# A change to a kernel

A Trainium2 kernel in raw Bass. Each change is traced through the code before it is run; then its result is given, and at the end why.

## The inputs

From the reference program:

~~~python
D_MODEL = 1024
BATCH = 1
SEQ = 512
DEPTH = 2
A_WIDTH = D_MODEL // 2
A_GROUPS = 4
A_GROUP_DIM = A_WIDTH // A_GROUPS
A_CHUNK = 128
HEAD_DIM = 64
B_HEADS = (D_MODEL // 2) // HEAD_DIM
B_KV_HEADS = 2
B_HPG = B_HEADS // B_KV_HEADS
B_WIDTH = B_HEADS * HEAD_DIM
KV_WIDTH = B_KV_HEADS * HEAD_DIM
N_BRANCH = 3
L_CMP = 32
STRIDE_CMP = 16
L_SEL = 64
N_SEL = 16
WINDOW = 256
QBLK = 128
SPLIT_SIZES = (A_WIDTH, A_WIDTH, B_WIDTH, KV_WIDTH, KV_WIDTH, KV_WIDTH, KV_WIDTH, KV_WIDTH, KV_WIDTH, B_HEADS * N_BRANCH)
IN_WIDTH = sum(SPLIT_SIZES)
POOL_WINDOWS = (2, 4, 8, 16)
POOL_GROUPS = 4
POOL_GROUP_DIM = D_MODEL // POOL_GROUPS
N_EXPERT_GROUPS = 4
EXPERTS_PER_GROUP = 8
D_EXPERT = 256
TOP_K_EXPERTS = 2
N_EVEN = (DEPTH + 1) // 2
N_ODD = DEPTH // 2
EPS = 1e-6
NEG_INF = -1e30
FORCE_SCORE = 1e4
kernel_name = 'hybrid_gmlp_nsa_pool_hmoe'
_drawn_inputs = setup_inputs
def setup_inputs(seed: int = 0) -> dict:
    key = jax.random.key(seed)
    keys = iter(jax.random.split(key, 32))
    def nrm(shape, scale):
        return jax.random.normal(next(keys), shape, jnp.float32) * scale
    def gain(shape, noise=0.05):
        return 1.0 + noise * jax.random.normal(next(keys), shape, jnp.float32)
    E, O, L = N_EVEN, N_ODD, DEPTH
    NG, EPG, F = N_EXPERT_GROUPS, EXPERTS_PER_GROUP, D_EXPERT
    return {
        'x': nrm((BATCH, SEQ, D_MODEL), 1.0),
        'mix_norm_even': gain((E, D_MODEL)),
        'w_in': nrm((E, D_MODEL, IN_WIDTH), D_MODEL ** -0.5),
        'a_v_gain': gain((E, A_GROUPS, A_GROUP_DIM)),
        'a_w_s': nrm((E, A_GROUPS, A_CHUNK, A_CHUNK), 0.5 * A_CHUNK ** -0.5),
        'a_b_s': gain((E, A_GROUPS, A_CHUNK), 0.1),
        'q_gain': gain((E, HEAD_DIM)),
        'k_gain': gain((E, N_BRANCH, HEAD_DIM)),
        'cmp_pe': nrm((E, L_CMP, HEAD_DIM), 0.5),
        'w_cmp_k': nrm((E, L_CMP, HEAD_DIM, HEAD_DIM), (L_CMP * HEAD_DIM) ** -0.5),
        'w_cmp_v': nrm((E, L_CMP, HEAD_DIM, HEAD_DIM), (L_CMP * HEAD_DIM) ** -0.5),
        'w_out': nrm((E, D_MODEL, D_MODEL), D_MODEL ** -0.5),
        'mix_norm_odd': gain((O, D_MODEL)),
        'w_pool': nrm((O, POOL_GROUPS, POOL_GROUP_DIM, POOL_GROUP_DIM), POOL_GROUP_DIM ** -0.5),
        'b_pool': nrm((O, POOL_GROUPS, POOL_GROUP_DIM), 0.01),
        'pool_scale': gain((O, D_MODEL), 0.1),
        'ffn_norm': gain((L, D_MODEL)),
        'w_router_group': nrm((L, D_MODEL, NG), D_MODEL ** -0.5),
        'b_router_group': nrm((L, NG), 0.01),
        'w_router_expert': nrm((L, D_MODEL, NG, EPG), D_MODEL ** -0.5),
        'b_router_expert': nrm((L, NG, EPG), 0.01),
        'w_exp_gate': nrm((L, NG, EPG, D_MODEL, F), D_MODEL ** -0.5),
        'w_exp_up': nrm((L, NG, EPG, D_MODEL, F), D_MODEL ** -0.5),
        'w_exp_down': nrm((L, NG, EPG, F, D_MODEL), F ** -0.5),
    }
def setup_inputs(seed=0):
    import zlib
    import numpy as np
    out = dict(_drawn_inputs(seed))
    spreads = {}
    factors = {'a_v_gain': 3.126,
     'k_gain': 3.462,
     'b_pool': 4.148,
     'b_router_group': 3.554,
     'b_router_expert': 2.988}
    for name, (base, spread) in spreads.items():
        noise = np.random.default_rng([zlib.crc32(name.encode()), seed]).standard_normal(out[name].shape)
        drawn = base * np.exp(spread * noise) if base else spread * noise
        out[name] = __import__('jax').numpy.asarray(drawn.astype(out[name].dtype))
    for name, factor in factors.items():
        out[name] = (out[name] * factor).astype(out[name].dtype)
    return out
~~~

## The kernel

This version passes the check below. Parts that the changes do not touch are left out, as marked.

~~~python
import concourse.bass as bass
from concourse import mybir
from contextlib import ExitStack
F32 = mybir.dt.float32
BF16 = mybir.dt.bfloat16
I32 = mybir.dt.int32
ALU = mybir.AluOpType
ACT = mybir.ActivationFunctionType
AX = mybir.AxisListType.X
P = 128
D = 1024
SEQ = 512
NB = SEQ // P
KD = D // P
# ... lines 15 to 17 left out
NH = 8
# ... lines 19 to 28 left out
def build(nc, t):
    ctx = ExitStack()
    with ctx:
        def sb(name, cols, dt=F32, parts=P):
            return ctx.enter_context(nc.sbuf_tensor(name, [parts, cols], dt))
        def sem(name):
            return ctx.enter_context(nc.semaphore(name))
# ... lines 36 to 38 left out
        NORM = sb("norm", 2 * NB * D)
# ... lines 40 to 43 left out
        ident = sb("ident", P)
# ... lines 45 to 64 left out
        gains = sb("gains", 4 * KD)
        r_bias = sb("r_bias", LAYERS * 36)
        w_r = sb("w_r", KD * 36)
# ... lines 68 to 79 left out
        vstd = mix[:, 512:528]
        vrstd = mix[:, 528:544]
# ... lines 82 to 96 left out
        def bank(i):
            return ps[i // 2][:, i % 2, :]
# ... lines 99 to 102 left out
        xT = NORM[:, 4096:8192].rearrange("p (k t) -> p k t", k=KD)
        pooled = NORM[:, 4096:8192].rearrange("p (b k t) -> p b k t", b=NB, k=KD)
# ... lines 105 to 108 left out
        ws_raw = W1[:, 11264:11776].rearrange("p (g s) -> p g s", g=4)
        wsT = W1[:, 11776:12288].rearrange("p (g t) -> p g t", g=4)
        wout = W1[:, 0:8192].rearrange("p (k n) -> p k n", k=KD)
# ... lines 112 to 125 left out
        v_gain = W1[:, 11776:12288]
# ... lines 127 to 129 left out
        sc = NORM[:, 2048:3072].rearrange("p (b h n) -> p b h n", b=NB, h=NH)
        scT = NORM[:, 3072:4096].rearrange("p (g t) -> p g t", g=2)
        pcT = R[:, 5120:6144].rearrange("p (j t) -> p j t", j=8)
        xg = [TMP[:, s * 1024:(s + 1) * 1024] for s in range(2)]
        xgT = TMP[:, 2048:3072].rearrange("p (k t) -> p k t", k=KD)
# ... lines 135 to 137 left out
        rx = [x.rearrange("p (k t) -> p k t", k=KD) for x in xg]
# ... lines 139 to 150 left out
        wg_rows = t["w_exp_gate"].rearrange("l g e (p k) f -> (l g e) p (k f)", k=KD)
        wu_rows = t["w_exp_up"].rearrange("l g e (p k) f -> (l g e) p (k f)", k=KD)
        wd_rows = t["w_exp_down"].rearrange("l g e (p j) d -> (l g e) p (j d)", j=2)
        CH = [("q", 1024, 512), ("kc_vc_ks_vs", 1536, 512), ("kw_vw_gates", 2048, 280),
# ... lines 155 to 161 left out
        s_x = sems("x_loaded", NB)
        s_w = sems("win_loaded", len(CH))
        s_gain = sem("first_gain_loaded")
        s_small = sem("small_loaded")
# ... lines 166 to 172 stand in the diff
        s_sq = sem("norm_squares")
        s_ms = sem("norm_mean")
        s_sd = sem("norm_std")
        s_rs = sem("norm_rstd")
# ... lines 177 to 181 left out
        s_pe_ = sem("proj_evac")
# ... lines 183 to 187 left out
        s_vn = sem("v_normed")
        s_vg = sem("v_gained")
        s_mt = sem("mix_transposed")
        s_mta = sem("mix_evac_act")
        s_mtv = sem("mix_evac_dve")
# ... lines 193 to 203 left out
        s_c1 = sem("cmp_shifted")
# ... lines 205 to 207 left out
        s_c5 = sem("cmp_prob_evac")
        s_csr = sem("cmp_scoresT_read")
# ... lines 210 to 217 left out
        s_ob = sem("values_read")
        s_yt = sem("mixed_transposed")
        s_yv = sem("mixedT_dve")
# ... lines 221 to 285 left out
        SMALL = 16 * 14
# ... lines 287 to 290 left out
        def out_bank(b, half):
            return bank(7) if b < NB - 1 else bank(2 + half)
# ... lines 293 to 300 left out
        def half(l, i, h):
# ... lines 302 to 324 left out
        def load_router(eng, l):
            wr = w_r[:, :].rearrange("p (k c) -> p k c", k=KD)
            eng.dma_start(wr[:, :, 0:4], t["w_router_group"][l].rearrange("(p k) g -> p k g", k=KD))\
               .then_inc(s_wr, 16)
            eng.dma_start(wr[:, :, 4:36], t["w_router_expert"][l].rearrange("(p k) g e -> p k (g e)", k=KD))\
# ... lines 330 to 332 left out
        def _(sp):
            gn = [t["mix_norm_even"][0], t["ffn_norm"][0], t["mix_norm_odd"][0], t["ffn_norm"][1]]
            def load_gain(n):
# ... lines 336 to 338 left out
                return sp.dma_start(gain_v[:, n, :], gn[n].rearrange("(p k) -> p k", k=KD))
# ... lines 340 to 342 left out
            def load_win(ch):
                _, c0, n = CH[ch]
                dst = win[ch % 2][:, 0:KD * n].rearrange("p (k n) -> p k n", k=KD)
                src = t["w_in"][0].rearrange("(p k) n -> p k n", k=KD)[:, :, c0:c0 + n]
# ... lines 347 to 375 left out
            for n in (1, 2, 3):
                load_gain(n).then_inc(s_small, 16)
            rb = r_bias[:, :].rearrange("p (l c) -> p l c", l=LAYERS)
            sp.dma_start(rb[:, :, 0:4], t["b_router_group"].unsqueeze(0).to_broadcast([P, LAYERS, 4])).then_inc(s_small, 16)
            sp.dma_start(rb[:, :, 4:36], t["b_router_expert"].rearrange("l g e -> l (g e)").unsqueeze(0)
                          .to_broadcast([P, LAYERS, 32])).then_inc(s_small, 16)
            sp.dma_start(v_gain, t["a_v_gain"].rearrange("o g d -> o (g d)").to_broadcast([P, 512])).then_inc(s_small, 16)
            sp.dma_start(kc_gain[:, :], t["k_gain"][0, 0:1, :].to_broadcast([P, HD])).then_inc(s_small, 16)
            with nc.allow_non_contiguous_dma(reason="a few columns of small vectors"):
                for h in range(2):
                    r = slice(HD * h, HD * h + HD)
                    sp.dma_start(q_gain[r, :], t["q_gain"].rearrange("o d -> d o")).then_inc(s_small, 16)
                    sp.dma_start(k_gain[r, :], t["k_gain"][0, 1:3, :].rearrange("r d -> d r")).then_inc(s_small, 16)
                sp.dma_start(b_s[:, :], t["a_b_s"][0].rearrange("g t -> t g")).then_inc(s_small, 16)
                for h in range(2):
                    sp.dma_start(pe[HD * h:HD * h + HD, :], t["cmp_pe"][0].rearrange("l d -> d l")).then_inc(s_small, 16)
            load_router(sp, 0)
            sp.dma_start(ws_raw, t["a_w_s"][0].rearrange("g t s -> t g s")).then_inc(s_ws, 16)
# ... lines 394 to 406 left out
                            sp.dma_start(wcmp[64 * g:64 * g + 64, w], t[name][0].rearrange("l d e -> d l e"))\
                              .then_inc(s_wcmp, 16)
            sp.wait_ge(s_pj, 16)
# ... lines 410 to 416 stand in the diff
                n = 1 + 2 * l
                if l == 0:
                    sp.wait_ge(s_ob, NB)
                    sp.dma_start(w_pool.rearrange("p (g i) e -> p g i e", g=4),
# ... lines 421 to 440 left out
                for i in range(3, MAIN):
                    for h in range(2):
                        sp.wait_ge(s_gud, half(l, i - 3, h if i in HALVED else 1))
# ... lines 444 to 480 left out
                if l == 0:
# ... lines 482 to 484 left out
                    sp.wait_ge(s_gud, half(0, MAIN - 1, 1))
# ... lines 486 to 496 left out
        def _(pool):
            g = nc.gpsimd
            count = [0]
            def link(ins):
                count[0] += 1
                ins.then_inc(s_gp, 1)
                pool.wait_ge(s_gp, count[0])
# ... lines 504 to 508 left out
            g.memset(ident[:, :], 0.0)
# ... lines 510 to 516 left out
            select(ident[:, :], 1.0, 0, [[-1, P]], 1, ALU.not_equal)
            pool.sem_inc(s_const, 1)
            link(g.tensor_copy(identb[:, :], ident[:, :]))
# ... lines 520 to 536 left out
            pool.wait_ge(s_mean, 1)
            g.memset(cmp_in[0][:, :, 31:32], 0.0).then_inc(s_cz, 1)
            g.memset(cmp_in[1][:, :, 31:32], 0.0).then_inc(s_cz, 1)
# ... lines 540 to 549 stand in the diff
            def experts(l):
                def gather_rows(buf, index):
                    return pool.indirect_dma_start(
# ... lines 553 to 601 left out
            def gain_router(l):
                pool.wait_ge(s_wr, 32 * (l + 1))
                wr = w_r[:, :].rearrange("p (k c) -> p k c", k=KD)
                g.tensor_tensor(wr, wr, gain_v[:, 1 + 2 * l, :].unsqueeze(2).to_broadcast([P, KD, 36]), ALU.mult)\
                 .then_inc(s_wrg, 1)
            gain_router(0)
            pool.wait_ge(s_ob, NB)
# ... lines 609 to 619 left out
            for i, w in enumerate((2, 4, 8, 16)):
                for m in (band, band0):
                    select(m[:, i, :], 0.0, 0, [[1, P]], -1)
                    select(m[:, i, :], 0.0, w - 1, [[-1, P]], 1)
                    link(g.tensor_tensor(m[:, i, :], m[:, i, :], ident[:, :], ALU.subtract))
# ... lines 625 to 627 left out
            scale = pool_sc.rearrange("p (g e) -> p g e", g=4)
            for i in range(2):
                wv = w_pool.rearrange("p (g i) e -> p g i e", g=4)[:, :, i, :]
                g.tensor_tensor(wv, wv, scale, ALU.mult).then_inc(s_ps, 1)
# ... lines 632 to 640 left out
        def _(act):
            a = nc.scalar
            count = [0]
            def link(ins):
                count[0] += 1
                ins.then_inc(s_av, 1)
                act.wait_ge(s_av, count[0])
# ... lines 648 to 653 left out
            def norm0():
# ... lines 655 to 659 left out
                for b in (0, 2):
                    a.activation(xs[:, b, :], x3[:, b, :], ACT.Copy, scale=rstd[:, b:b + 1]).then_inc(s_xs[b], 1)
# ... lines 662 to 665 left out
            def rows(n, b):
# ... lines 667 to 671 left out
                a.activation(xs[:, b, :], x3[:, b, :], ACT.Copy,
                             scale=rstd[:, n * NB + b:n * NB + b + 1]).then_inc(s_xs[b], 1)
            def raw_out(l, b):
                act.wait_ge(s_rt, NB * l + b + 1)
                a.activation(rx[b % 2][:, 4:8, :], bank(raw_bank(l, b) + 1).rearrange("p (k t) -> p k t", k=4),
                             ACT.Copy).then_inc(s_rxa, 1)
            def pooled_out(b):
                act.wait_ge(s_pt2, b + 1)
                for k in range(4, 8):
                    ins = a.activation(pooled[:, b, k, :], bank(2 * (b % 2) + 1)[:, (k - 4) * P:(k - 3) * P], ACT.Copy,
                                       scale=gain_v[:, 2, k:k + 1])
# ... lines 683 to 687 left out
            def norm_evac(n):
                for b in range(NB):
                    act.wait_ge(s_tp, 2 * b + 2)
                    for k in range(4):
                        ins = a.activation(xT[:, 4 + k, b * P:(b + 1) * P],
                                           bank(2 * (b % 2) + 1)[:, k * P:(k + 1) * P], ACT.Copy,
                                           scale=gain_v[:, n, 4 + k:5 + k])
# ... lines 695 to 698 left out
            act.wait_ge(s_small, SMALL)
            link(a.activation(q_gain[:, :], q_gain[:, :], ACT.Copy, scale=HD ** -0.5))
            def proj_tile(ch, b):
# ... lines 702 to 704 left out
                if ch == 0:
                    a.activation(q[:, b, :].rearrange("p (i g d) -> p g i d", i=4, g=2),
                                 src.rearrange("p (g i d) -> p g i d", g=2, i=4), ACT.Copy).then_inc(s_pe_, 1)
                elif ch == 1:
                    a.activation(kv[:, b, 0:512], src, ACT.Copy).then_inc(s_pe_, 1)
                elif ch == 2:
                    a.activation(kv[:, b, 512:768], src[:, 0:256], ACT.Copy)
                    a.activation(gate[:, b * 24:(b + 1) * 24], src[:, 256:280], ACT.Exp, scale=-1.0).then_inc(s_pe_, 1)
                else:
                    a.activation(v[:, b, :], src, ACT.Gelu).then_inc(s_pe_, 1)
                    act.wait_ge(s_pe_, i + 1)
# ... lines 716 to 719 left out
            act.wait_ge(s_pe_, 12)
# ... lines 721 to 726 left out
            def q_out(i):
                act.wait_ge(s_mt, 3 + i)
                a.activation(qT[:, i, :], bank((0, 1, 3, 0)[i]), ACT.Copy, scale=q_gain[:, 0:1]).then_inc(s_mta, 1)
            def k_out(r):
                act.wait_ge(s_mt, 7 + r)
                a.activation(kT[:, r, :], bank((1, 3)[r]), ACT.Copy, scale=k_gain[:, r:r + 1]).then_inc(s_mta, 1)
            def gate_rows_out(b):
                act.wait_ge(s_pj, 17 + b)
                a.activation(u[:, b, :], bank(7), ACT.Copy).then_inc(s_pe_, 1)
# ... lines 736 to 749 left out
            a.activation(vstd[:, :], vsq[:, :], ACT.Sqrt).then_inc(s_std, 1)
            a.activation(early_out[:, 0:1], rstd[:, 0:1], ACT.Exp)
            act.wait_ge(s_cs, 1)
            a.activation(scT[:, 0, :], bank(5), ACT.Copy).then_inc(s_csr, 1)
# ... lines 754 to 762 left out
            def values_out(b):
                act.wait_ge(s_pv, b + 1)
                a.activation(xT[:, 4:8, b * P:(b + 1) * P], bank(6).rearrange("p (i t) -> p i t", i=4), ACT.Copy)\
                 .then_inc(s_ob, 1)
            def cmp_probs_out(j):
# ... lines 768 to 773 stand in the diff
            exps(0)
            exps(1)
            gate_rows_out(0)
            for n, un in enumerate(UNITS):
                nb = key_blocks(un)
                act.wait_ge(s_pt, n + 1)
                a.activation(pT[:, n % 2, 0:nb], ps[2][:, :, :].rearrange("p c n -> p (c n)")[:, 0:256 * nb]
# ... lines 781 to 804 stand in the diff
                a.activation(rt["expo"], rt["exin"], ACT.Exp).then_inc(s_r2, 1)
                load_table(ACT.Silu)
            def experts(l):
                n = 1 + 2 * l
                def slots_out():
                    for k in range(4):
                        ins = a.activation(xgT[:, k, :], bank(0)[:, k * P:(k + 1) * P], ACT.Copy,
                                           scale=gain_v[:, n, k:k + 1])
# ... lines 813 to 815 left out
                def hidden_out():
                    return a.activation(hidT, bank(3)[:, 0:2 * P].rearrange("p (j t) -> p j t", j=2), ACT.Copy)
                def rows_out(i):
# ... lines 819 to 823 left out
                    a.activation(ys[i % 2][:, 0:512], bank(4), ACT.Copy).then_inc(s_yr, 1)
                act.wait_ge(s_xp, pair(l, 0))
                slots_out().then_inc(s_xe, 1)
                for i in range(MAIN):
                    act.wait_ge(s_gud, half(l, i, 1))
# ... lines 829 to 838 left out
                    if i == 2:
                        act.wait_ge(s_pmt, l + 1)
                        a.activation(pair_mix, bank(6), ACT.Copy).then_inc(s_pmr, 1)
                    if i == OV:
# ... lines 843 to 845 left out
                        with act.Fori(1, OVER_PAIRS + 1) as j:
                            with act.If(n_over + 1 > j):
# ... lines 848 to 855 left out
                                a.activation(ys[0][:, 0:512], bank(4), ACT.Copy).then_inc(v_act[l], 1)
# ... lines 857 to 862 left out
                for h in range(2):
                    act.wait_ge(s_y, pair(l, MAIN - 1)) if h else act.wait_ge(s_lh, l + 1)
                    a.activation(ys[1][:, 512 * h:512 * h + 512], bank(4 + h), ACT.Copy).then_inc(s_ly, 1)
# ... lines 866 to 912 left out
        def _(dve):
            ve = nc.vector
            count = [0]
            def link(ins):
                count[0] += 1
                ins.then_inc(s_dv, 1)
                dve.wait_ge(s_dv, count[0])
            def tt(out, in0, in1, op):
                return ve.tensor_tensor(out, in0, in1, op)
            def bc(ap, axis, shape):
                return ap.unsqueeze(axis).to_broadcast(shape)
            def norm0():
# ... lines 925 to 927 left out
                ve.reciprocal(rstd[:, 0:NB], std[:, 0:NB]).then_inc(s_rs, 1)
# ... lines 929 to 935 left out
            def rroot(n, b):
                dve.wait_ge(s_sd, stat(n, b))
                c = slice(n * NB + b, n * NB + b + 1)
                ve.reciprocal(rstd[:, c], std[:, c]).then_inc(s_rs, 1)
# ... lines 940 to 943 left out
            def mixer_add(b, half):
                dve.wait_ge(s_op, 2 * b + half + 1)
                dst = x3[:, b, half * 512:half * 512 + 512]
                tt(dst, dst, out_bank(b, half), ALU.add).then_inc(s_x1, 1)
# ... lines 948 to 959 left out
            def pooled_out(b):
                dve.wait_ge(s_pt2, b + 1)
                tt(pooled[:, b, 0:4, :], bank(2 * (b % 2)).rearrange("p (k t) -> p k t", k=4),
                   bc(gain_v[:, 2, 0:4], 2, [P, 4, P]), ALU.mult).then_inc(s_p2v, 1)
# ... lines 964 to 968 left out
            def norm_evac(n):
                for b in range(NB):
                    dve.wait_ge(s_tp, 2 * b + 1)
                    tt(xT[:, 0:4, b * P:(b + 1) * P], bank(2 * (b % 2)).rearrange("p (k t) -> p k t", k=4),
                       bc(gain_v[:, n, 0:4], 2, [P, 4, P]), ALU.mult).then_inc(s_tv, 1)
# ... lines 974 to 976 left out
            dve.wait_ge(s_small, SMALL)
# ... lines 978 to 982 left out
            ve.reciprocal(gate[:, :], gate[:, :])
            dve.wait_ge(s_std, 1)
            link(ve.reciprocal(hrstd[:, :], hstd[:, :]))
            qv = q.rearrange("p b (h d) -> p b h d", d=HD)
            hv = hrstd[:, 0:32].rearrange("p (b h) -> p b h", b=NB)
            for b in range(NB):
                tt(qv[:, b], qv[:, b], bc(hv[:, b], 2, [P, NH, HD]), ALU.mult).then_inc(s_qk_n, 1)
            for r in range(2):
                c0 = 256 + 256 * r
                for b in range(NB):
                    kk = kv[:, b, c0:c0 + 128].rearrange("p (g d) -> p g d", g=2)
                    ks = hrstd[:, 32 + 8 * r + 2 * b:34 + 8 * r + 2 * b]
                    ins = tt(kk, kk, bc(ks, 2, [P, 2, HD]), ALU.mult)
                ins.then_inc(s_qk_n, 1)
            dve.wait_ge(s_cz, 2)
            for r in range(2):
                dve.wait_ge(s_mt, 1 + r)
                link(ve.tensor_copy(rawT[:, r, :], bank(r)))
                dve.sem_inc(s_mtv, 1)
                for half in range(2):
                    src = rawT[:, r, 16 * half:16 * half + 496].rearrange("p (n j) -> p j n", j=16)
                    ins = tt(cmp_in[r][:, 16 * half:16 * half + 16, 0:31], src,
                             bc(pe[:, 16 * half:16 * half + 16], 2, [P, 16, 31]), ALU.add)
                ins.then_inc(s_ci, 1)
            def v_sum(b):
# ... lines 1008 to 1016 stand in the diff
            link(ve.tensor_copy(kcn[0:HD, 0:HD], bank(2)[0:HD, 0:HD]))
            link(tt(kcsq[0:HD, :], kcn[0:HD, 0:HD], kcn[0:HD, 0:HD], ALU.mult))
            link(ve.tensor_reduce(csq[0:HD, 0:1], kcsq[0:HD, :], AX, ALU.add))
# ... lines 1020 to 1026 left out
            link(ve.reciprocal(csq[0:HD, 2:3], csq[0:HD, 1:2]))
# ... lines 1028 to 1036 left out
            c_add = cmp_add[:, :].rearrange("p (b n) -> p b n", b=NB)
            c_01 = cmp_01[:, :].rearrange("p (b n) -> p b n", b=NB)
            scf = sc.rearrange("p b h n -> p (b h) n")
            g4 = gate[:, :].rearrange("p (b h r) -> p b h r", b=NB, h=NH)
# ... lines 1041 to 1047 stand in the diff
                dve.wait_ge(s_c1, 2)
                link(ve.tensor_reduce(cmax[:, :], scf, AX, ALU.max))
                tt(scf, scf, bc(cmax[:, :], 2, [P, NB * NH, 32]), ALU.subtract).then_inc(s_c1, 1)
            def cmp_sum():
                dve.wait_ge(s_c2, 1)
                link(ve.tensor_reduce(csum[:, :], scf[:, :, 0:31], AX, ALU.add))
                for b in range(NB):
                    ins = tt(sc[:, b], sc[:, b], bc(c_01[:, b], 1, [P, NH, 32]), ALU.mult)
                link(ins)
            def cmp_scale():
                link(ve.reciprocal(csum[:, :], csum[:, :]))
                link(tt(csum[:, :].rearrange("p (b h) -> p b h", b=NB), csum[:, :].rearrange("p (b h) -> p b h", b=NB),
                        g4[:, :, :, 0], ALU.mult))
                tt(scf, scf, bc(csum[:, :], 2, [P, NB * NH, 32]), ALU.mult).then_inc(s_c3, 1)
# ... lines 1062 to 1068 stand in the diff
                uu = u[:, :, gg * P:(gg + 1) * P]
                ve.scalar_tensor_tensor(uu, bank((5, 7)[gg % 2]).rearrange("p (c d) -> p c d", c=NB), b_s[:, gg:gg + 1],
                                        uu, ALU.add, ALU.mult).then_inc(s_ya, 1)
            def gated_out(k):
                dve.wait_ge(s_yt, k + 1)
                ve.tensor_copy(xT[:, k, :], bank(5)).then_inc(s_yv, 1)
            def maxes(n):
# ... lines 1076 to 1079 left out
                ins = tt(sp_[:, :, width - P:width], sp_[:, :, width - P:width], bc(mask_causal, 1, [P, 2, P]), ALU.add)
                if br == 1 and b >= 2:
                    ins = tt(sp_[:, :, 0:P], sp_[:, :, 0:P], bc(mask_window, 1, [P, 2, P]), ALU.add)
# ... lines 1083 to 1085 left out
            def scale_probs(n):
# ... lines 1087 to 1090 left out
                link(ve.reciprocal(cf, psum_row[:, 2 * n:2 * n + 2]))
                for h in range(2):
                    pr = prob[:, n % 2, h, 0:width]
                    ins = ve.tensor_scalar(pr, pr, coef[:, 2 * n + h:2 * n + h + 1],
                                           g4[:, b, 4 * h + i, 1 + br:2 + br], ALU.mult, ALU.mult)
                ins.then_inc(s_sc, 1)
            dve.wait_ge(s_const, 2)
# ... lines 1098 to 1104 stand in the diff
                scale_probs(n)
# ... lines 1106 to 1146 stand in the diff
            def route(l):
                lgt = rt["lgt"].rearrange("p (b c) -> p b c", b=NB)
                n = 1 + 2 * l
                dve.wait_ge(s_lg, NB * (l + 1))
                dve.wait_ge(s_rs, stat(n, NB - 1))
                link(tt(lgt, bank(LOGIT_BANK[l])[:, 0:144].rearrange("p (b c) -> p b c", b=NB),
                        bc(rstd[:, n * NB:(n + 1) * NB], 2, [P, NB, 36]), ALU.mult))
                link(tt(lgt, lgt, bc(r_bias[:, l * 36:(l + 1) * 36], 1, [P, NB, 36]), ALU.add))
                def first_max(src, n, mx, eq, tmp, mi, hot):
                    v3 = lambda ap: ap.rearrange("p (b n) -> p b n", b=NB)
                    link(ve.tensor_reduce(mx, src, AX, ALU.max))
                    link(tt(v3(eq), src, bc(mx, 2, [P, NB, n]), ALU.is_equal))
                    link(ve.scalar_tensor_tensor(v3(tmp), v3(eq), -64.0, bc(col32[:, 0:n], 1, [P, NB, n]),
                                                 ALU.mult, ALU.add))
                    link(ve.tensor_reduce(mi, v3(tmp), AX, ALU.min))
                    link(tt(v3(hot), v3(tmp), bc(mi, 2, [P, NB, n]), ALU.is_equal))
                first_max(lgt[:, :, 0:4], 4, rt["gmax"], rt["eq4"], rt["t4"], rt["gmin"], rt["ghot"])
                tt(rt["exin"][:, 0:16].rearrange("p (b n) -> p b n", b=NB), lgt[:, :, 0:4],
                   bc(rt["gmax"], 2, [P, NB, 4]), ALU.subtract)
# ... lines 1166 to 1168 left out
                link(tt(prod, le, bc(ghot, 3, [P, NB, 4, 8]), ALU.mult))
# ... lines 1170 to 1177 left out
                for c, h in enumerate((rt["h1"], rt["h2"])):
                    ins = tt(O[:, c], bc(h.rearrange("p (b e) -> p b e", b=NB), 2, [P, NB, 4, 8]),
                             bc(ghot, 3, [P, NB, 4, 8]), ALU.mult)
# ... lines 1181 to 1187 left out
                link(ve.reciprocal(weight[:, 0:4], rt["p1"]))
# ... lines 1189 to 1199 left out
                link(tt(v3(rt["A"]), v3(rank), bc(slot0[:, :], 1, [P, NB, NE]), ALU.add))
                link(tt(v3(rt["ge"]), v3(rt["ge"]), bc(rt["B"], 1, [P, NB, NE]), ALU.mult))
                link(tt(rt["A"], rt["A"], rt["ge"], ALU.add))
                link(tt(rt["pS"].rearrange("p (c n) -> p c n", c=2), rt["O"].rearrange("p (c n) -> p c n", c=2),
                        bc(rt["A"], 1, [P, 2, 128]), ALU.mult))
# ... lines 1205 to 1213 left out
                link(tt(OCh, bc(col32[:, 0:PAIRS], 1, [P, 8, PAIRS]), bc(rt["pc"], 2, [P, 8, PAIRS]), ALU.is_equal))
                tt(OC[:, :, 0, :], OCh, bc(tok_lo[:, :], 2, [P, 8, PAIRS]), ALU.mult)
                tt(OC[:, :, 1, :], OCh, bc(tok_hi[:, :], 2, [P, 8, PAIRS]), ALU.mult)
                link(tt(OA, bc(col128[:, :], 1, [P, 8, P]), bc(rt["pm"], 2, [P, 8, P]), ALU.is_equal))
# ... lines 1218 to 1229 left out
                tt(tb[0:1], bc(rt["B"][0:1, :], 1, [1, MAX_OVER, NE]), bc(col32[0:1, 0:MAX_OVER], 2, [1, MAX_OVER, NE]),
# ... lines 1231 to 1248 left out
            def experts(l):
                n = 1 + 2 * l
                def slots_out():
                    return tt(xgT[:, 4:8, :], bank(1).rearrange("p (k t) -> p k t", k=4),
                              bc(gain_v[:, n, 4:8], 2, [P, 4, P]), ALU.mult)
# ... lines 1254 to 1344 left out
        def _(pe_):
            te = nc.tensor
            mm = te.matmul
            def norm_transpose(n):
                for b in range(NB):
# ... lines 1350 to 1353 left out
                    xv = xs[:, b, :].rearrange("p (c k) -> p k c", k=KD)
                    for k in range(KD):
                        ins = te.transpose(bank(2 * (b % 2) + k // 4)[:, (k % 4) * P:(k % 4 + 1) * P],
                                           xv[:, k, :], ident[:, :])
                        if k % 4 == 3:
                            ins.then_inc(s_tp, 1)
            def keep_warm(n, o):
                for _ in range(n):
                    mm(o, identb, masks[:, 0:512], start=True, stop=True)
            def raw_rows(l, b):
# ... lines 1364 to 1366 left out
                xv = x3[:, b, :].rearrange("p (c k) -> p k c", k=KD)
                for k in range(KD):
                    ins = te.transpose(bank(raw_bank(l, b) + k // 4)[:, (k % 4) * P:(k % 4 + 1) * P], xv[:, k, :],
                                       ident[:, :])
                ins.then_inc(s_rt, 1)
            def logits(l, b):
                wr = w_r[:, :].rearrange("p (k c) -> p k c", k=KD)
# ... lines 1374 to 1376 left out
                for k in range(KD):
                    ins = mm(bank(LOGIT_BANK[l])[:, b * 36:(b + 1) * 36], rx[b % 2][:, k, :], wr[:, k, :],
                             start=(k == 0), stop=(k == KD - 1))
# ... lines 1380 to 1384 left out
            def project(ch, b):
                n = CH[ch][2]
                w = win[ch % 2][:, 0:KD * n].rearrange("p (k n) -> p k n", k=KD)
# ... lines 1388 to 1390 left out
                if i >= 4:
                    pe_.wait_ge(s_pe_, i - 3)
                for k in range(KD):
                    ins = mm(bank(4 + i % 4)[:, 0:n], xT[:, k, b * P:(b + 1) * P], w[:, k, :],
                             start=(k == 0), stop=(k == KD - 1))
                ins.then_inc(s_pj, 1)
            def transpose_blocks(o, src, c0):
                for b in range(NB):
                    ins = te.transpose(o[:, b * P:(b + 1) * P], src[:, b, c0:c0 + P], ident[:, :])
# ... lines 1400 to 1403 left out
            pe_.wait_ge(s_pe_, 8)
# ... lines 1405 to 1409 left out
            pe_.wait_ge(s_mtv, 1)
            transpose_blocks(bank(0), q, 0)
            pe_.wait_ge(s_mtv, 2)
# ... lines 1413 to 1429 left out
            pe_.wait_ge(s_mta, 3)
            transpose_blocks(bank(3), kv, 512)
            project(3, 3)
# ... lines 1433 to 1446 stand in the diff
                f = first_key(br, b)
                nb = key_blocks(UNITS[n])
                if n >= 2:
# ... lines 1450 to 1455 left out
            def cmp_scores():
                pe_.wait_ge(s_kv, 1)
                pe_.wait_ge(s_pe_, 16)
                for i in range(4):
                    for g in range(2):
                        r = slice(HD * g, HD * g + HD)
                        ins = mm(bank(5 + g)[32 * i:32 * i + 32, :], kcT[r, :], qT[r, i, :], start=True, stop=True,
# ... lines 1463 to 1476 stand in the diff
                    pe_.wait_ge(s_c3, 1)
                else:
                    pe_.wait_ge(s_c5, 1)
                for j in range(4 * half, 4 * half + 4):
                    b, g = j // 2, j % 2
                    ins = te.transpose(bank(5)[:, (j % 4) * P:(j % 4 + 1) * P],
                                       sc[:, b, 4 * g:4 * g + 4, :].rearrange("p h n -> p (h n)"), ident[:, :])
# ... lines 1484 to 1498 stand in the diff
                  .then_inc(s_zd, 1)
            def gated_rows(k):
                if k < 2:
                    pe_.wait_ge(s_ya, 3 + k)
                elif k == 2:
                    pe_.wait_ge(s_yv, 1)
                else:
                    pe_.wait_ge(s_yc, 1)
# ... lines 1507 to 1566 stand in the diff
                br, b, i = un
                f, nb = first_key(br, b), key_blocks(un)
                if n + 2 < len(UNITS):
                    scores(n + 2)
                pe_.wait_ge(s_sc, n + 1)
                for a in range(nb):
                    for h in range(2):
                        ins = te.transpose(bank(4 + a // 2)[:, (a % 2) * 256 + h * P:(a % 2) * 256 + (h + 1) * P],
                                           prob[:, n % 2, h, a * P:(a + 1) * P], ident[:, :])
# ... lines 1576 to 1583 stand in the diff
                for a in range(nb):
                    for h in range(2):
                        vc = 384 + 256 * br + h * HD
                        mm(bank(6)[HD * h:HD * h + HD, i * P:(i + 1) * P], kv[:, f + a, vc:vc + HD],
                           pT[:, n % 2, a, h, :], start=False, stop=False)
                if n % 8 == 7:
                    pe_.wait_ge(s_c5, 2)
                    for i in range(4):
                        for h in range(2):
                            ins = mm(bank(6)[HD * h:HD * h + HD, i * P:(i + 1) * P], v_cmp[:, i, h, :],
# ... lines 1594 to 1605 stand in the diff
            logits(0, 2)
            logits(0, 3)
            def route(l):
                keep_warm(20, bank(7))
# ... lines 1610 to 1620 left out
                keep_warm(20, bank(4))
# ... lines 1622 to 1627 left out
            def experts(l):
                def slots_in(x):
                    xv = x.rearrange("p (c k) -> p k c", k=KD)
                    for k in range(KD):
                        ins = te.transpose(bank(k // 4)[:, (k % 4) * P:(k % 4 + 1) * P], xv[:, k, :], ident[:, :])
                    return ins
                def gate_up(w, ks):
                    for k in ks:
                        for a in range(2):
                            ins = mm(bank(2)[64 * a:64 * a + 64, :], xgT[:, k, 64 * a:64 * a + 64],
                                     gu[w][:, a, :, k * FE:(k + 1) * FE], start=(k == 0), stop=(k == KD - 1))
                    return ins
                def hidden_in():
                    hv = hid.rearrange("p (c j) -> p j c", j=2)
                    for jj in range(2):
                        ins = te.transpose(bank(3)[:, jj * P:(jj + 1) * P], hv[:, jj, :], ident[:, :])
                    return ins
                def down(w, half):
                    for jj in range(2):
                        for a in range(2):
                            c0 = jj * D + half * 512
                            ins = mm(bank(4 + half)[64 * a:64 * a + 64, :], hidT[:, jj, 64 * a:64 * a + 64],
                                     dn[w][:, a, c0:c0 + 512], start=(jj == 0), stop=(jj == 1))
# ... lines 1651 to 1665 left out
                def down_pair(i):
                    w = SLOTS[l][i % 3]
                    pe_.wait_ge(s_he, pair(l, i))
                    pe_.wait_ge(s_dnl[w], 32 * slot_fill(l, i))
                    if i:
# ... lines 1671 to 1677 stand in the diff
                    if i < OV:
                        transpose_pair(i + 1)
                    if i:
                        down_pair(i - 1)
                    if i == 2:
                        pe_.wait_ge(s_pm, l + 1)
                        for b in range(NB):
                            ins = te.transpose(bank(6)[:, b * P:(b + 1) * P], pair_mix[:, b * P:(b + 1) * P], ident[:, :])
# ... lines 1686 to 1691 left out
                with pe_.Fori(1, OVER_PAIRS + 1) as j:
                    with pe_.If(n_over + 1 > j):
# ... lines 1694 to 1698 left out
                        gate_up(w, range(KD)).then_inc(v_pe[l], 1)
# ... lines 1700 to 1733 left out
            def pool_rows(b):
# ... lines 1735 to 1738 left out
                for c in range(KD):
# ... lines 1740 to 1758 left out
            keep_warm(18, bank(0))
# ... lines 1760 to 1798 left out
~~~

## The check

Each version is built for the chip and then run in the instruction-level simulator with its race detector on. The run must end, and the outputs must be finite and agree with the reference within bounds. A version can fail by a data race, a semaphore race, a deadlock, NaN or inf, wrong values, a read of memory that it has not written, or a refusal by the build. The simulator fills memory that was never written with NaN and refuses most reads of bytes that still belong to an earlier tile.

## Change 1, to the kernel above

~~~diff
--- before.py
+++ after.py
@@ -166,7 +166,8 @@
         s_wr = sem("router_loaded")
         s_wcmp = sem("wcmp_loaded")
         s_ws = sem("ws_loaded")
-        s_wout = sem("wout_loaded")
+        s_wout = sem("wout_first_half_loaded")
+        s_woutb = sem("wout_second_half_loaded")
         s_poolw = sem("pool_weights_loaded")
         s_pool0 = sem("pool_consts")
         s_const = sem("consts")
@@ -410,7 +411,7 @@
             for g in range(2):
                 rows = t["w_out"][0, 512 + 256 * g:768 + 256 * g, :]
                 sp.dma_start(wout[HD * g:HD * g + HD, 4:8, :], rows.rearrange("(i d) n -> d i n", d=HD))\
-                  .then_inc(s_wout, 16)
+                  .then_inc(s_woutb, 16)
             sp.wait_ge(s_pj, 20)
             sp.dma_start(wout[:, 0:4, :], t["w_out"][0, 0:512, :].rearrange("(k p) n -> p k n", p=P)).then_inc(s_wout, 16)
             for l in range(LAYERS):
@@ -540,10 +541,6 @@
             pool.wait_ge(s_cm, 1)
             g.memset(v_cmp, 0.0).then_inc(s_cz, 1)
             g.memset(zero_w, 0.0).then_inc(s_cz, 1)
-            pool.wait_ge(s_small, SMALL)
-            for b in range(NB):
-                pool.wait_ge(s_vn, b + 1)
-                g.tensor_tensor(v[:, b, :], v[:, b, :], v_gain, ALU.mult).then_inc(s_vg, 1)
             pool.wait_ge(s_mtv, 3)
             g.affine_select(out=wsT, in_=wsT, compare_op=ALU.is_ge, fill=0.0, base=0,
                             pattern=[[0, 4], [1, P]], channel_multiplier=-1).then_inc(s_wsm, 1)
@@ -768,6 +765,12 @@
                 act.wait_ge(s_c4, j + 1)
                 a.activation(pcT[:, 4 * j:4 * j + 4, :], bank(5).rearrange("p (j t) -> p j t", j=4), ACT.Copy)\
                  .then_inc(s_c5, 1)
+            def v_norm(b):
+                act.wait_ge(s_vn, 1)
+                for gg in range(4):
+                    vv = v[:, b, gg * P:(gg + 1) * P]
+                    ins = a.activation(vv, vv, ACT.Copy, scale=vrstd[:, 4 * b + gg:4 * b + gg + 1])
+                ins.then_inc(s_vn, 1)
             def gated_out(k):
                 act.wait_ge(s_yt, k + 1)
                 a.activation(xT[:, k, :], bank(7), ACT.Copy).then_inc(s_yc, 1)
@@ -781,24 +784,26 @@
                              .rearrange("p (a h t) -> p a h t", h=2, t=P), ACT.Copy).then_inc(s_pa, 1)
                 if n + 2 < len(UNITS):
                     exps(n + 2)
-                if n in (1, 3, 5):
-                    gate_rows_out((n + 1) // 2)
-                if n == 3:
+                if n < 4:
+                    v_norm(n)
+                if n == 2:
                     act.wait_ge(s_c1, 3)
                     a.activation(sc, sc, ACT.Exp).then_inc(s_c2, 1)
+                if n in (2, 5, 8):
+                    gate_rows_out((n + 1) // 3)
+                if n == 5:
+                    cmp_probs_out(0)
                 if n == 6:
-                    cmp_probs_out(0)
-                if n == 7:
                     cmp_probs_out(1)
                 if n % 8 == 7:
                     values_out(un[1])
-                if n == 8:
+                if n == 9:
                     act.wait_ge(s_pe_, 20)
                     a.activation(u, u, ACT.Gelu).then_inc(s_pe_, 1)
                     a.activation(early_out[:, 1:2], rstd[:, 0:1], ACT.Exp)
-                if n == 11:
+                if n == 12:
                     gated_out(1)
-                if n == 12:
+                if n == 13:
                     gated_out(3)
             def route(l):
                 act.wait_ge(s_r1, l + 1)
@@ -1008,9 +1013,9 @@
                 dve.wait_ge(s_vs, b + 1)
                 return ve.tensor_reduce(vsq[:, 4 * b:4 * b + 4], v_squares[:, b].rearrange("p (g d) -> p g d", d=P),
                                         AX, ALU.add)
-            def v_norm(b):
-                vv = v[:, b, :].rearrange("p (g d) -> p g d", g=4)
-                tt(vv, vv, bc(vrstd[:, 4 * b:4 * b + 4], 2, [P, 4, P]), ALU.mult).then_inc(s_vn, 1)
+            def v_gained(b):
+                dve.wait_ge(s_vn, b + 2)
+                tt(v[:, b, :], v[:, b, :], v_gain, ALU.mult).then_inc(s_vg, 1)
             v_sum(0)
             v_sum(1)
             dve.wait_ge(s_cm, 1)
@@ -1041,7 +1046,7 @@
             def cmp_mask(j):
                 dve.wait_ge(s_cst, j + 1)
                 for b in (2 * j, 2 * j + 1):
-                    ins = tt(sc[:, b], bank(5)[:, (b % 2) * 256:(b % 2) * 256 + 256].rearrange("p (h n) -> p h n", h=NH),
+                    ins = tt(sc[:, b], bank(5 + j)[:, (b % 2) * 256:(b % 2) * 256 + 256].rearrange("p (h n) -> p h n", h=NH),
                              bc(c_add[:, b], 1, [P, NH, 32]), ALU.add)
                 ins.then_inc(s_c1, 1)
             def cmp_shift():
@@ -1062,7 +1067,7 @@
             def spatial_out():
                 dve.wait_ge(s_mt, 9)
                 dve.wait_ge(s_vg, NB)
-                ve.tensor_copy(wsT, bank(7).rearrange("p (g t) -> p g t", g=4)).then_inc(s_mtv, 1)
+                ve.tensor_copy(wsT, bank(5).rearrange("p (g t) -> p g t", g=4)).then_inc(s_mtv, 1)
             def gated(gg):
                 dve.wait_ge(s_pe_, 21)
                 dve.wait_ge(s_zd, gg + 1)
@@ -1098,7 +1103,7 @@
             maxes(0)
             maxes(1)
             dve.wait_ge(s_std, 3)
-            link(ve.reciprocal(vrstd[:, :], vstd[:, :]))
+            ve.reciprocal(vrstd[:, :], vstd[:, :]).then_inc(s_vn, 1)
             dve.wait_ge(s_cs, 1)
             ve.tensor_copy(scT[:, 1, :], bank(6)).then_inc(s_csr, 1)
             for n in range(len(UNITS)):
@@ -1106,41 +1111,42 @@
                 if n + 2 < len(UNITS):
                     maxes(n + 2)
                 if n == 0:
-                    v_norm(0)
-                    v_norm(1)
+                    cmp_mask(0)
+                    cmp_mask(1)
                 if n == 1:
-                    cmp_mask(0)
-                    v_norm(2)
+                    cmp_shift()
                 if n == 2:
-                    cmp_mask(1)
-                    v_norm(3)
+                    v_gained(0)
                 if n == 3:
-                    cmp_shift()
+                    cmp_sum()
                 if n == 4:
-                    cmp_sum()
+                    cmp_scale()
                 if n == 5:
-                    cmp_scale()
+                    v_gained(1)
+                    v_gained(2)
                 if n == 6:
+                    v_gained(3)
+                if n == 8:
                     spatial_out()
-                if n == 9:
+                if n == 10:
                     gated(0)
                     gated(1)
-                if n == 10:
+                if n == 11:
                     gated(2)
                     gated(3)
-                if n == 11:
+                if n == 12:
                     gated_out(0)
-                if n == 12:
+                if n == 13:
                     gated_out(2)
-                if n == 14:
+                if n == 16:
                     mixer_add(0, 0)
-                if n == 16:
+                if n == 19:
                     mixer_add(0, 1)
-                if n == 18:
+                if n == 21:
                     mixer_add(1, 0)
-                if n == 22:
+                if n == 23:
                     mixer_add(1, 1)
-                if n == 26:
+                if n == 27:
                     mixer_add(2, 0)
                 if n == 30:
                     mixer_add(2, 1)
@@ -1433,14 +1439,14 @@
             pe_.wait_ge(s_kn, 1)
             pe_.wait_ge(s_vb, 1)
             te.transpose(bank(2)[:, 0:64], kcn[0:64, :], ident[0:64, 0:64]).then_inc(s_kt, 1)
-            def gate_rows(b, half):
+            def gate_rows(b, k0, k1):
                 w = win[0].rearrange("p (k n) -> p k n", k=KD)
-                if half == 0:
+                if k0 == 0:
                     pe_.wait_ge(s_w[4], 16)
                     pe_.wait_ge(s_pe_, 16 + b)
-                for k in range(4 * half, 4 * half + 4):
+                for k in range(k0, k1):
                     ins = mm(bank(7), xT[:, k, b * P:(b + 1) * P], w[:, k, :], start=(k == 0), stop=(k == KD - 1))
-                if half:
+                if k1 == KD:
                     ins.then_inc(s_pj, 1)
             def scores(n):
                 br, b, i = UNITS[n]
@@ -1463,14 +1469,11 @@
                                  tile_position=(HD * g, 32 * i))
                 ins.then_inc(s_cs, 1)
             def cmp_scores_back(j):
-                if j == 0:
-                    pe_.wait_ge(s_csr, 2)
-                else:
-                    pe_.wait_ge(s_c1, 1)
+                pe_.wait_ge(s_csr, 2)
                 for b in (2 * j, 2 * j + 1):
                     for g in range(2):
                         c0 = (b % 2) * 256 + g * P
-                        ins = te.transpose(bank(5)[:, c0:c0 + P], scT[:, g, b * P:(b + 1) * P], ident[:, :])
+                        ins = te.transpose(bank(5 + j)[:, c0:c0 + P], scT[:, g, b * P:(b + 1) * P], ident[:, :])
                 ins.then_inc(s_cst, 1)
             def cmp_probs(half):
                 if half == 0:
@@ -1484,15 +1487,15 @@
                 ins.then_inc(s_c4, 1)
             def spatial_weights():
                 pe_.wait_ge(s_ws, 16)
-                pe_.wait_ge(s_pe_, 20)
+                pe_.wait_ge(s_c5, 2)
                 for gg in range(4):
-                    ins = te.transpose(bank(7)[:, gg * P:(gg + 1) * P], ws_raw[:, gg, :], ident[:, :])
+                    ins = te.transpose(bank(5)[:, gg * P:(gg + 1) * P], ws_raw[:, gg, :], ident[:, :])
                 ins.then_inc(s_mt, 1)
             def spatial(gg):
                 if gg == 0:
                     pe_.wait_ge(s_wsm, 1)
                     pe_.wait_ge(s_vg, NB)
-                    pe_.wait_ge(s_c5, 2)
+                    pe_.wait_ge(s_pe_, 20)
                 if gg >= 2:
                     pe_.wait_ge(s_ya, gg - 1)
                 mm(bank((5, 7)[gg % 2]), wsT[:, gg, :], v[:, :, gg * P:(gg + 1) * P], start=True, stop=True)\
@@ -1507,60 +1510,61 @@
                 for b in range(NB):
                     ins = te.transpose(bank((5, 7)[k % 2])[:, b * P:(b + 1) * P], u[:, b, k * P:(k + 1) * P], ident[:, :])
                 ins.then_inc(s_yt, 1)
-            def out_proj(b, half, part):
-                if part == 0:
-                    pe_.wait_ge(s_wout, 48)
+            def out_proj(b, half, j0, j1):
+                if j0 == 0:
+                    pe_.wait_ge(s_woutb, 32)
                     pe_.wait_ge(s_ob, b + 1)
-                    pe_.wait_ge(s_yv, 2)
                     pe_.wait_ge(s_yc, 2)
                     if b < NB - 1 and 2 * b + half:
                         pe_.wait_ge(s_x1, 2 * b + half)
-                for k in (range(4, 8) if part == 0 else range(4)):
+                for j in range(j0, j1):
+                    k = (j + 4) % KD
+                    if k == 0:
+                        pe_.wait_ge(s_wout, 16)
+                        pe_.wait_ge(s_yv, 2)
                     ins = mm(out_bank(b, half), xT[:, k, b * P:(b + 1) * P], wout[:, k, half * 512:(half + 1) * 512],
-                             start=(k == 4), stop=(k == 3))
-                if part:
+                             start=(j == 0), stop=(j == KD - 1))
+                if j1 == KD:
                     ins.then_inc(s_op, 1)
             def between(n):
-                if n < 6:
-                    gate_rows(1 + n // 2, n % 2)
-                if n == 1:
-                    cmp_scores_back(0)
-                if n == 2:
-                    cmp_scores_back(1)
+                if n < 9:
+                    gate_rows(1 + n // 3, (0, 3, 6)[n % 3], (3, 6, 8)[n % 3])
+                if n == 5:
+                    cmp_probs(0)
                 if n == 6:
-                    cmp_probs(0)
+                    cmp_probs(1)
+                if n == 8:
                     spatial_weights()
-                if n == 7:
-                    cmp_probs(1)
                 if n == 9:
+                    pe_.wait_ge(s_pe_, 20)
+                    keep_warm(8, bank(7))
+                if n == 10:
                     spatial(0)
                     spatial(1)
-                if n == 10:
+                if n == 11:
                     spatial(2)
                     spatial(3)
-                if n == 11:
+                if n == 12:
                     gated_rows(0)
                     gated_rows(1)
-                if n == 12:
+                if n == 13:
                     gated_rows(2)
                     gated_rows(3)
-                if 13 <= n <= 16:
-                    out_proj(0, (n - 13) // 2, (n - 13) % 2)
-                if n in (17, 18):
-                    out_proj(1, 0, n - 17)
-                if n in (21, 22):
-                    out_proj(1, 1, n - 21)
-                if n in (25, 26):
-                    out_proj(2, 0, n - 25)
-                if n in (29, 30):
-                    out_proj(2, 1, n - 29)
-            gate_rows(0, 0)
+                if 14 <= n <= 19:
+                    out_proj(0, (n - 14) // 3, (0, 3, 6)[(n - 14) % 3], (3, 6, 8)[(n - 14) % 3])
+                if 20 <= n <= 23:
+                    out_proj(1, (n - 20) // 2, (0, 4)[n % 2], (4, 8)[n % 2])
+                if 25 <= n <= 30:
+                    out_proj(2, (n - 25) // 3, (0, 3, 6)[(n - 25) % 3], (3, 6, 8)[(n - 25) % 3])
+            gate_rows(0, 0, 4)
             pe_.wait_ge(s_mta, 6)
             pe_.wait_ge(s_kv, 1)
             scores(0)
             scores(1)
             cmp_scores()
-            gate_rows(0, 1)
+            gate_rows(0, 4, 8)
+            cmp_scores_back(0)
+            cmp_scores_back(1)
             pe_.wait_ge(s_cz, 4)
             pe_.wait_ge(s_csr, 2)
             for n, un in enumerate(UNITS):
@@ -1576,8 +1580,7 @@
                 ins.then_inc(s_pt, 1)
                 between(n)
                 if n % 8 == 0:
-                    if b:
-                        pe_.wait_ge(s_ob, b)
+                    pe_.wait_ge(s_ob, b) if b else pe_.wait_ge(s_c1, 2)
                     for h in range(2):
                         mm(bank(6)[HD * h:HD * h + HD, :], zero_w, masks[:, 0:512], start=True, stop=False)
                 pe_.wait_ge(s_pa, n + 1)
@@ -1594,12 +1597,10 @@
                                      pcT[:, 2 * b + h, :], start=False, stop=(i == 3))
                     ins.then_inc(s_pv, 1)
             raw_rows(0, 0)
-            out_proj(3, 0, 0)
-            out_proj(3, 0, 1)
+            out_proj(3, 0, 0, 8)
             raw_rows(0, 1)
             logits(0, 0)
-            out_proj(3, 1, 0)
-            out_proj(3, 1, 1)
+            out_proj(3, 1, 0, 8)
             raw_rows(0, 2)
             logits(0, 1)
             raw_rows(0, 3)
@@ -1671,7 +1672,7 @@
                         pe_.wait_ge(s_yr, 2 * pair(l, i - 1) - 2 * l)
                     down(w, 0)
                     down(w, 1).then_inc(s_y, 1)
-                keep_warm(36, bank(0))
+                keep_warm(46 if l == 0 else 34, bank(0))
                 transpose_pair(0)
                 for i in range(OV + 1):
                     gate_up_pair(i)
~~~

### Trace

1. The hunks in order.
 - Semaphores: `s_wout` is renamed and `s_woutb` added.
 - SP: the two DMAs into `wout[.., 4:8, :]` now raise `s_woutb`. The DMA into `wout[:, 0:4, :]` keeps `s_wout`.
 - Pool: the `s_small` wait and the `v`*`v_gain` products go.
 - ACT: `v_norm(b)` is new. The loop positions of the `sc` exp, `gate_rows_out`, `cmp_probs_out`, gelu and `gated_out` move.
 - DVE: `v_gained` replaces `v_norm`, `cmp_mask(j)` reads `bank(5 + j)`, `spatial_out` reads bank 5, the `vrstd` reciprocal raises `s_vn`, and loop positions move.
 - PE: `gate_rows` and `out_proj` take ranges. `cmp_scores_back` uses banks 5 and 6 before the loop. `spatial_weights` moves to bank 5. A `keep_warm` is added at n=9. The bank 6 zeroing waits on `s_c1`. The warm-up count before the expert loop changes.

2. `s_wout` and `s_woutb`. The two DMAs give `s_woutb` 32, and `pe_.wait_ge(s_woutb, 32)` stands where j0 == 0. The third gives `s_wout` 16, waited on at k == 0. With `k = (j + 4) % KD`, j=0..3 read k=4..7 and j=4 is k=0. For parts (0,3),(3,6),(6,8) the k=0 wait falls inside the second part, before its first read of `wout[:, 0:4]`. Each full total is awaited alone. The first-half DMA follows `sp.wait_ge(s_pj, 20)`, and 16 projections plus 4 gate rows make 20 at n=8. Every printed wait fits.

3. Pool loses its `s_small` wait. Does `gain_router(0)` now read `gain_v[:, 1, :]` without order after its DMA? Before it stands `pool.wait_ge(s_mtv, 3)`. The first two `s_mtv` counts come from the rawT copies and the third only from `spatial_out`. DVE issues `spatial_out` after `dve.wait_ge(s_small, SMALL)`. So the gain load precedes the Pool read through DVE.

4. `s_vn`. DVE's reciprocal gives 1, and ACT's `v_norm(0..3)` give 2, 3, 4, 5. ACT waits for 1 before any of its own increments, so no count is ambiguous. `v_gained(b)` waits b+2: 2 at n=2, 3 and 4 at n=5, 5 at n=6. ACT supplies these at n=0, 1, 2, 3. Four activations share one increment on the last, and the Trainium skill's ScalarE queue (PSUM page) is strict FIFO. Each block's four slices are disjoint. The gelu that wrote `v` was followed by `act.wait_ge(s_pe_, i + 1)`. The squares are summed on DVE before the reciprocal, so their reads of `v` come before `s_vn` 1. The scale is a [P,1] slice in SBUF, as in `rows`.

5. `v_gain` and `wsT` share W1[11776:12288]. Could `spatial_out` overwrite the gain while it is being read? DVE executes `dve.wait_ge(s_vg, NB)` first, and four `v_gained` raise 4. The read of `v_gain` follows DVE's own `s_small` wait. That closes both sides.

6. Compressed scores. PE waits `s_csr` 2, so ACT has read bank 5 and DVE bank 6. It then transposes j=0 into bank 5 and j=1 into bank 6. DVE reads them at n=0, `s_c1` going to 1 and then 2. Is bank 6 zeroed under that read? PE now executes `pe_.wait_ge(s_c1, 2)` when b is 0. DVE iteration 0 needs only `scores(2)`, issued earlier in PE iteration 0, and `s_cst`, raised before the loop. There is no cycle. `c_add` is covered by `dve.wait_ge(s_const, 2)`.

7. Chain of the compressed softmax. `cmp_shift` at DVE n=1 brings `s_c1` to 3. ACT n=2 takes it and raises `s_c2`. `cmp_sum` is at n=3 and `cmp_scale` at n=4, raising `s_c3`. PE `cmp_probs(0)` is at n=5, ACT `cmp_probs_out(0)` at n=5, PE `cmp_probs(1)` at n=6 with `s_c5` 1, and ACT out at n=6. PE n=7 wants `s_c5` 2, which ACT n=6 gave. Each wait points to earlier or already issued work. Whether `pcT` in R has an older tenant is on lines left out; its write comes one unit earlier but after the same projections.

8. Gate rows. b=0 runs before the loop as k 0..3 and 4..7. b=1 runs at n=0,1,2, b=2 at 3,4,5, b=3 at 6,7,8. Starts wait `s_pe_` 16+b: 17 from `gate_rows_out(0)`, 18 from ACT n=2, 19 from ACT n=5. Ends raise `s_pj` 18, 19, 20 in `between(2)`, `between(5)`, `between(8)`, and ACT takes them at n=2, 5, 8. At n=2 PE is past `s_pt` 3 and needs nothing of ACT iteration 2 before `between(2)` ends. Does `values_out(0)` at n=7 overwrite `xT` under b=3? It writes tokens 0..127, and b=3 reads 384..511.

9. Bank 5 against the probability transposes at `bank(4 + a // 2)`. The `n % 8` tests give eight units per b, which puts b=0 and b=1 at n<16. Block b cannot need more than b+1 key blocks, so n<16 uses bank 4 only. From n=16 bank 5 may be written. Its last reader, `gated_out(2)`, is at DVE n=13, ahead of the `s_sc` counts PE awaits, and `out_proj(0, 0, ..)` also waited `s_yv` 2.

10. Spatial part. `spatial_weights` at n=8 waits `s_c5` 2, so bank 5 is free, and raises `s_mt` to 9. DVE n=8 copies it and raises `s_mtv` 3, then Pool raises `s_wsm`. `spatial(0)` at n=10 waits `s_wsm`, so bank 5 has been read, and `s_pe_` 20, so bank 7 has been read. `keep_warm(8, bank(7))` follows its own `s_pe_` 20 wait, and no engine reads bank 7 until `spatial(1)` restarts it. Gelu at ACT n=9 makes `s_pe_` 21 for `gated(0)` at n=10. `spatial(2)` and `(3)` wait `s_ya` 1 and 2, met by DVE n=10.

11. `gated_rows(0)` and `(1)` at n=12 wait `s_ya` 3 and 4, from DVE n=11. Rows 2 and 3 at n=13 wait `s_yv` 1 and `s_yc` 1, from DVE and ACT n=12. ACT n=13 gives `s_yc` 2 for `out_proj` at n=14, which frees bank 7 too.

12. Output projection. (0,0) is at n=14..16 with its add at DVE n=16. (0,1) is at 17..19, add at 19. (1,0) is at 20,21, where n%2 gives (0,4) then (4,8), add at 21. (1,1) is at 22,23, add at 23. (2,0) is at 25..27, add at 27. (2,1) is at 28..30, add at 30. The `s_x1` waits 1 to 5 are met by the add before each. `s_ob` 2 and 3 come from ACT n=15 and n=23. `start` is true at j=0 and `stop` at j=7, once per group. Matmuls between go to other banks, and by the Trainium skill's PSUM page the first matmul clears only its own bank. b=3 uses (0, 8) in one call.

13. The riskiest new access is `cmp_scores_back(1)` in bank 6 ahead of the value accumulation. It is closed by `pe_.wait_ge(s_c1, 2)`. Next is the lost Pool wait, closed by `s_mtv` 3 through DVE. The 46 or 34 warm-up matmuls only change a count. No fault was found. What remains is unseen aliases in R and `mix`. The forecast is that it passes.

Verdict before the run: it passes the check (chance of passing: 88 in 100).

### Result

The version passed the check. It also gave the right result on a Trainium2 chip.

## Why change 1 passed

A near version failed with a semaphore race:

~~~text
SemaphoreRace: PE (I-3948) waits for semaphore $114 wout_loaded >= 32, which can be met by SP (I-96) (incremented it to 16), SP (I-97) (incremented it to 32) and also by SP (I-97) (incremented it to 32), SP (I-99) (incremented it to 48): on hardware the wait may pass after either.
~~~

From that version to this one:

~~~diff
--- before.py
+++ after.py
@@ -167,5 +167,6 @@
         s_wcmp = sem("wcmp_loaded")
         s_ws = sem("ws_loaded")
-        s_wout = sem("wout_loaded")
+        s_wout = sem("wout_first_half_loaded")
+        s_woutb = sem("wout_second_half_loaded")
         s_poolw = sem("pool_weights_loaded")
         s_pool0 = sem("pool_consts")
@@ -411,5 +412,5 @@
                 rows = t["w_out"][0, 512 + 256 * g:768 + 256 * g, :]
                 sp.dma_start(wout[HD * g:HD * g + HD, 4:8, :], rows.rearrange("(i d) n -> d i n", d=HD))\
-                  .then_inc(s_wout, 16)
+                  .then_inc(s_woutb, 16)
             sp.wait_ge(s_pj, 20)
             sp.dma_start(wout[:, 0:4, :], t["w_out"][0, 0:512, :].rearrange("(k p) n -> p k n", p=P)).then_inc(s_wout, 16)
@@ -1512,5 +1513,5 @@
             def out_proj(b, half, j0, j1):
                 if j0 == 0:
-                    pe_.wait_ge(s_wout, 32)
+                    pe_.wait_ge(s_woutb, 32)
                     pe_.wait_ge(s_ob, b + 1)
                     pe_.wait_ge(s_yc, 2)
@@ -1520,5 +1521,5 @@
                     k = (j + 4) % KD
                     if k == 0:
-                        pe_.wait_ge(s_wout, 48)
+                        pe_.wait_ge(s_wout, 16)
                         pe_.wait_ge(s_yv, 2)
                     ins = mm(out_bank(b, half), xT[:, k, b * P:(b + 1) * P], wout[:, k, half * 512:(half + 1) * 512],
~~~

The change splits the `wout` wait in `out_proj`, which was already issued in parts, so the PE may start on `wout[:, 4:8]` before needing `wout[:, 0:4]`. That is where it could most easily have broken: three SP DMAs fill `wout`, and the early wait needs only the first two.

The near version kept one semaphore and had `pe_.wait_ge(s_wout, 32)`. The third DMA waits only for `s_pj` 20, reached in `between(8)`, while the PE reaches its wait at n=14. Nothing orders that DMA's increment after the wait, or after the increments of the first two DMAs. The message says the wait can be met by I-96 and I-97 (to 32), and also by I-97 and I-99 (to 48). A total of 32 therefore does not prove that both second-half loads landed. The DMA page says the same of the chip: increments of DMAs in flight on one semaphore can fill each other's count.

Here the two `wout[.., 4:8, :]` loads raise `s_woutb`, whose whole total is `pe_.wait_ge(s_woutb, 32)`. The remaining load alone raises `s_wout`, awaited by `pe_.wait_ge(s_wout, 16)` at `k == 0`. The kernel before the change was safe because it waited for 48, the sum of all three. The deciding rule comes from the message and is backed by the DMA page.

The trace in hindsight. The forecast was right. Step 2 decided it: it counted 32 and 16, placed the `k == 0` wait before the first use of `wout[:, 0:4]`, and noted "Each full total is awaited alone", which is what the near version lacked. Step 13 did not rank this place among the riskiest.

Step 6 is false in "DVE iteration 0 needs only `scores(2)`": `scale_probs(0)` comes first and reads `psum_row` for unit 0. No cycle follows, since the PE awaits `s_sc` 1 before the zeroing anyway.

Steps 7 and 13 left the older tenants of R and `mix` open, on left-out lines; the pass settles them for the simulator's checks, and the chip run gave the right result.

To carry over. When a wait on a semaphore shared by several DMAs is split so that it needs only some of them, check whether each remaining DMA's increment is ordered after the wait or after the increments that the wait counts. If one is ordered after neither, the partial count proves nothing: either that order is added, or each group gets its own semaphore awaited at its full total, or the wait stays at the sum of all the DMAs, as in the kernel before the change.
